# Windowed attention plus two-direction gated linear attention with output projection

A Trainium2 kernel in Tile, and a series of changes to it. Each change is traced through the code, then its result is given.

The kernel fixes its issue order while it is traced: generators yield PE times to `Sched`, which interleaves a main stream with a filler stream of dense projections and calls deferred closures once `S.pe` passes their due time. The input, laid out as eight blocks of 128 tokens, is split into the high and low parts `uh` and `ul`, and `mm3` sums three matmuls per product in PSUM. Eight pairs of attention heads run first, with rows scaled by `rs` and gates by its broadcast copy `rbc`; four gated linear attention heads follow, each with a backward pass over chunks 7 to 1 and then a forward pass over all eight. Gated results go to the DRAM tile `o_scr`, which `out_proj` and `quadrant_in` read for the output projection. Tile turns the traced order into semaphore waits and slot releases; PE, VectorE, ScalarE, GpSimd and the SP DMA queue run under those waits.

## The inputs

The reference program's inputs, by name, type and shape:

~~~text
x: float32 [1, 1024, 1024]
meta_tokens: float32 [16, 1024]
norm_g: float32 [1, 1024]
w_in: float32 [1, 1024, 7200]
w_decay_fwd: float32 [1, 16, 512]
b_decay_fwd: float32 [1, 512]
w_decay_bwd: float32 [1, 16, 512]
b_decay_bwd: float32 [1, 512]
gla_out_norm_g: float32 [1, 256]
q_norm_g: float32 [1, 64]
k_norm_g: float32 [1, 64]
rpb: float32 [1, 16, 15, 31]
meta_bias: float32 [1, 16, 16]
w_out: float32 [1, 2048, 1024]
~~~

## The kernel

This version passes the check below. Parts that the changes do not touch are left out, as marked.

~~~python
import heapq
from contextlib import ExitStack
import concourse.bass as bass
import concourse.tile as tile
from concourse import mybir
from concourse._compat import with_exitstack
F32 = mybir.dt.float32
F32R = mybir.dt.float32r
U32 = mybir.dt.uint32
AF = mybir.ActivationFunctionType
OP = mybir.AluOpType
AX = mybir.AxisListType
PSUM = bass.MemoryType.PSUM
DRAM = bass.MemoryType.DRAM
EPS = 1e-6
BIG = 1.0e30
NKB = 8
NPAIR = 8
BLK = 144
NW = 9
WARM = 12
FIRST = tuple((b, k) for k in range(8) for b in range(4))
QSCALE = 128.0 ** -0.5
PUMP_NS = (468.0, 331.0)
GV_NS = 975.0
Q_NS = 1420.0
KMT_NS = 1635.0
NAT_DONE_NS = (7200.0, 4516.0)
FIN_NS = 3688.0
ATTN_NS = 7000.0
NORM_NS = (1500.0, 2100.0)
VLOAD_NS = (1514.0, 651.0)
TAIL_NS = (3600.0, 2000.0)
PV_AT = (0.5, 0.5, 0.5, 0.5, 0.5, 0.88, 0.5, 0.5)
STEP_AT = (0.85, 2.05, 3.1, 4.2, 5.2, 5.9, 6.95, 8.0)
RUN_NS = 2700.0
BWD_NS = (1800.0, 1523.0, 1844.0, 1892.0)
PK_NS = (5400.0, 2300.0, 2300.0, 2300.0)
AT_NS = 1900.0
R_NS = 5600.0
R0_NS = 1200.0
POST_NS = (798.0, 3564.0)
DEC_NS = (3400.0, 900.0, 3100.0, 700.0, 900.0)
BWD_MORE = {(1, 4): 900.0, (3, 4): 900.0}
FWD_AT = (7, 6, 5, 4, 3)
SIG_NS = (6480.0, 10000.0, 16000.0)
GSIG_NS = (1341.0, 2056.0, 4959.0)
GSIG1_NS = 3111.0
START_AT = {
    "load": {4: 5, 5: 9, 6: 29, 7: 31},
    "rows": {0: 1, 1: 3, 2: 24, 3: 27, 4: 36, 5: 39, 6: 46, 7: 50},
    "split": {4: 31, 5: 36, 6: 42, 7: 51},
    "rstd": {0: 23, 1: 26, 2: 34, 3: 38, 4: 45, 5: 49, 6: 54, 7: 58},
    "evac": {0: 33, 1: 37, 2: 41, 3: 44, 4: 52, 5: 56, 6: 62},
    "spread": {0: 62},
}
BANKS = {0: ("pd", 2), 1: ("pd", 2), 2: ("po", 1), 3: ("pp", 2), 4: ("pp", 2), 5: ("pd", 2), 6: ("pd", 2), 7: ("po", 1)}
PUMP_AT = 6
SPREAD_NS = 9000.0
META_NS = (7000.0, 10000.0, 15000.0)
MASK_NS = 4000.0
LAG = 4
SILU_STEP = 1
WD_AT = (2, 4)
WD_NS = 5500.0
WD_LOW_NS = (300.0, 5000.0, 9000.0)
class Sched:
    def __init__(self):
        self.pe = 0.0
        self.heap = []
        self.n = 0
        self.filler = None
        self.done = set()
        self.fill = 0.0
        self.pt_free = 0.0
    def defer(self, ns, fn, late=False):
        state = []
        def once():
            if not state:
                state.append(1)
                fn()
        self.n += 1
        heapq.heappush(self.heap, (self.pe + ns, self.n, once, late))
        return once
    def adv(self, ns):
        self.pe += ns
        while self.heap and self.heap[0][0] <= self.pe:
            heapq.heappop(self.heap)[2]()
    def flush(self, late=True):
        kept = []
        while self.heap:
            e = heapq.heappop(self.heap)
            if late or not e[3]:
                e[2]()
            else:
                kept.append(e)
        self.heap = kept
    def step_filler(self):
# ... lines 99 to 102 left out
        except StopIteration:
            self.filler = None
            return False
        self.adv(c)
        self.fill += c
        return True
    def until(self, key):
        while key not in self.done:
            if not self.step_filler():
                self.flush(late=False)
                assert key in self.done, key
    def run(self, main):
        for kind, val in main:
            if kind == "w":
                self.adv(val)
            elif kind == "gap":
                t = self.pe + val
                while self.pe < t and self.step_filler():
                    pass
                if self.pe < t:
                    self.adv(t - self.pe)
            elif kind == "to":
                while self.fill < val and self.step_filler():
# ... lines 126 to 155 left out
):
    nc = tc.nc
    pe, dve, act, pool, sp = nc.tensor, nc.vector, nc.scalar, nc.gpsimd, nc.sync
    S = Sched()
    ctx.enter_context(tc.manual_schedule())
    def f32(ap):
        return ap.bitcast(F32)
    psum = ctx.enter_context(tc.tile_pool(name="psum", bufs=2, space=PSUM))
    dram = ctx.enter_context(tc.tile_pool(name="dram", bufs=1, space=DRAM))
    con = ctx.enter_context(tc.tile_pool(name="con", bufs=1))
    wp = ctx.enter_context(tc.tile_pool(name="wp", bufs=NW))
    shr = ctx.enter_context(tc.tile_pool(name="shr", bufs=4))
    upool_cm = tc.tile_pool(name="upool", bufs=1, side="right")
    upool = upool_cm.__enter__()
    o_scr = dram.tile([16, 128, 1024], F32, name="o_scr")
    v_scr = dram.tile([4, 1024, 2, 256], F32, name="v_scr")
    def ps_tile(tag, name, bufs):
        return psum.tile([128, 512], F32, tag=tag, name=name, bufs=bufs)
    def pt_tile(name, hold):
        S.pt_free = S.pe + hold
        return ps_tile("pt", name, 1)
    def pt_wait():
        if S.pt_free > S.pe:
            yield ("gap", S.pt_free - S.pe)
    ident = con.tile([128, 128], F32, name="ident")
    epsm = con.tile([128, 16], F32, name="epsm")
    ones = con.tile([128, 128], F32, name="ones")
    gT = con.tile([128, 8], F32, name="gT")
    rs = con.tile([128, 8], F32, name="rs")
    pool.memset(epsm, -0.5)
    gk_t = con.tile([128, 1], F32, name="gk_t")
    qkg_t = con.tile([128, 2], F32, name="qkg_t")
    def rstd(dst, ss, inv_n, eng_n):
        pool.tensor_scalar(dst, ss, inv_n, EPS, OP.mult, OP.add)
        pool.tensor_tensor(dst, dst, epsm[: dst.shape[0], :eng_n], OP.pow)
    gpool = [None]
    pieces = []
    def add_block(key, aps, pack=1):
        pieces.extend((key, i, pack, a) for i, a in enumerate(aps))
# ... lines 195 to 210 left out
    NRAW = 5
    def piece_dma(j):
        if j < len(pieces) and not isinstance(pieces[j][3], str):
            a = pieces[j][3]
            t = wp.tile([128, 512], F32, tag="raw", name=f"raw{j}", bufs=NRAW)
            sp.dma_start(t[:, : a.shape[1]], a)
            raw[j] = t
    def piece_split(j):
        if j < len(pieces):
            key, i, pack, a = pieces[j]
            n = 512 if isinstance(a, str) else a.shape[1]
            wh = wp.tile([128, 512], F32R, tag="wh", name=f"wh{j}")
            wl = wp.tile([128, 512], F32R, tag="wl", name=f"wl{j}")
# ... lines 224 to 242 left out
    def pump():
        assert nsplit[0] < allowed[0] or nsplit[0] >= len(pieces)
        piece_split(nsplit[0])
        nsplit[0] += 1
    def release(ns=0.0):
        allowed[0] += 1
        S.defer(ns, lambda: pump() if nsplit[0] < allowed[0] else None, late=True)
    uh = upool.tile([128, NKB, 1024], F32R, name="uh")
    ul = upool.tile([128, NKB, 1024], F32R, name="ul")
    um = upool.tile([128, NKB, 48], F32R, name="um")
    rbc = upool.tile([128, 1024], F32, name="rbc")
    na_stack = ExitStack()
    nap = na_stack.enter_context(tc.tile_pool(name="nap", bufs=1))
    K1 = [nap.tile([128, 8, BLK], F32R, name=f"K1_{a}") for a in range(2)]
    K2 = [nap.tile([128, 8, BLK], F32R, name=f"K2_{a}") for a in range(2)]
    Q2 = [[nap.tile([128, 256], F32R, name=f"Q2_{a}{e}") for e in range(2)] for a in range(2)]
    VM = nap.tile([128, 8, 128], F32, name="VM")
    kvs = [nap.tile([128, 256], F32, name=f"kvm{i}") for i in range(2)]
    xv = nap.tile([128, 8, 128], F32, tag="vnat", name="xv", bufs=2)
    kmr = nap.tile([128, 16], F32, name="kmr")
    def zt_tile(name, pool_=None):
        if pool_ is not None:
            return pool_.tile([128, 1024], F32, tag="zt2", name=name, bufs=2)
        return shr.tile([128, 1024], F32, tag="zt", name=name, bufs=3)
    def flat(t):
        return t.rearrange("p b d -> p (b d)")[:, 0:1024]
    xs, xr = {}, {}
    def x_tile(b):
        if b == 3:
            xs[b] = [rbc]
        elif b in (4, 5):
            xs[b] = [nap.tile([128, 256], F32, tag="nat", name=f"x{b}_{i}", bufs=12) for i in range(4)]
        else:
            xs[b] = [zt_tile(f"x{b}")]
    def x_load(b):
        x_tile(b)
        n = 1024 // len(xs[b])
        for i, t in enumerate(xs[b]):
            sp.dma_start(t, xt[b][:, n * i : n * i + n])
    def x_part(b, k0, k1, queue):
        fs = slice(128 * k0, 128 * k1)
        queue.dma_start(xs[b][0][:, fs], xt[b][:, fs])
    def x_rows(b):
        xr[b] = flat(VM if b % 2 else xv)
        sp.dma_start(xr[b], xn[b])
# ... lines 288 to 304 left out
    pool.memset(f32(um[:, :, 16:32]), 0.0)
    warm = ps_tile("pt", "warm", 1)
    for _ in range(WARM):
        pe.matmul(warm[:, 0:128], ones, ones, start=True, stop=True)
    def u_part(b, k):
        xk = xs[b][0][:, k * 128 : k * 128 + 128]
        ts = slice(b * 128, b * 128 + 128)
        act.activation(uh[:, k, ts], xk, AF.Copy)
        dve.tensor_tensor(ul[:, k, ts], xk, f32(uh[:, k, ts]), OP.subtract)
    def u_split(b):
# ... lines 315 to 322 left out
        for ks, x3 in parts:
            act.activation(uh[:, ks, ts], x3, AF.Copy)
        for ks, x3 in parts:
            dve.tensor_tensor(ul[:, ks, ts], x3, f32(uh[:, ks, ts]), OP.subtract)
    def u_rstd(b):
        st = nap.tile([128, 2], F32, tag="ust", name=f"ust{b}", bufs=2)
        for i in range(2):
            half = xr[b][:, 512 * i : 512 * i + 512]
            act.activation(half, half, AF.Square, accum_out=st[:, i : i + 1])
        dve.tensor_tensor(st[:, 0:1], st[:, 0:1], st[:, 1:2], OP.add)
        rstd(rs[:, b : b + 1], st[:, 0:1], 1.0 / 1024, 1)
    def u_spread(half):
        ps = ps_tile("ps", f"rb{half}", 2)
        for i in range(4):
            b = 4 * half + i
            pe.matmul(ps[:, 128 * i : 128 * i + 128], rs[:, b : b + 1].to_broadcast([128, 128]), ident, start=True, stop=True)
        act.activation(rbc[:, 512 * half : 512 * half + 512], ps, AF.Copy)
        S.adv(460)
    def u_meta():
        xm = nap.tile([128, 256], F32, tag="nat", name="xm", bufs=12)
        sq = nap.tile([128, 256], F32, tag="nat", name="sqm", bufs=12)
        sp.dma_start(xm[:, 0:128], metat)
        r = sq[:, 128:144]
        def squares():
            act.activation(sq[:, 0:128], xm[:, 0:128], AF.Square)
            dve.tensor_reduce(sq[:, 144:160], sq[:, 0:128].rearrange("p (k t) -> p t k", k=NKB), AX.X, OP.add)
        def spread():
            ps = pt_tile("ssm", 1000)
            pe.matmul(ps[:, 0:16], ones, sq[:, 144:160], start=True, stop=True)
            dve.tensor_scalar(r, ps[:, 0:16], 1.0 / 1024, EPS, OP.mult, OP.add)
            pool.tensor_tensor(r, r, epsm, OP.pow)
        def parts():
            xv3 = xm[:, 0:128].rearrange("p (k t) -> p k t", k=NKB)
            dve.tensor_tensor(xv3, xv3, r[:, None, :].to_broadcast([128, NKB, 16]), OP.mult)
            act.activation(um[:, :, 0:16], xv3, AF.Copy)
            dve.tensor_tensor(um[:, :, 32:48], xv3, f32(um[:, :, 0:16]), OP.subtract)
        for ns, fn in zip(META_NS, (squares, spread, parts)):
            S.defer(ns, fn)
    def mm3(ps, ah, al, bh, bl, start, stop, more=False):
        pe.matmul(ps, ah, bh, start=start, stop=False, skip_group_check=more)
        pe.matmul(ps, ah, bl, start=False, stop=False, skip_group_check=more)
        pe.matmul(ps, al, bh, start=False, stop=stop, skip_group_check=more)
    def first_pair(key, c1, hook):
        ps = [ps_tile(BANKS[b][0], f"pn_{key[0]}{key[1]}_{b}", BANKS[b][1]) for b in range(4)]
        for i, (b, k) in enumerate(FIRST):
            u_part(b, k)
# ... lines 369 to 375 left out
        return ps
    def natural(key, b, c0, c1, pump_last=False, hooks={}, spread=0.0, tag=("pd", 2)):
        ps = ps_tile(tag[0], f"pn_{key[0]}{key[1]}_{b}", tag[1])
        cs = slice(b * 128, b * 128 + 128)
        for k in range(NKB):
# ... lines 381 to 386 left out
            if pump_last and last:
                release(spread * k)
            yield 3 * (c1 - c0) / 2.4
        return ps
    def transposed(key, c0, evac, pump_last=False, lag=LAG, tags=(("pd", 2), ("pd", 2)), within=None):
        ps = [None, None]
        ws = slice(c0, c0 + 128)
        order = sorted([(k + lag * half, half, k) for half in range(2) for k in range(NKB)])
        for _, half, k in order:
            if within and (half, k) == (1, 2):
                within()
            if k == 0:
                ps[half] = ps_tile(tags[half][0], f"pz_{key[0]}{key[1]}_{c0}_{half}", tags[half][1])
            while (key, k) not in split:
                pump()
            wh, wl, last = split[(key, k)]
            ts = slice(half * 512, half * 512 + 512)
            mm3(ps[half], wh[:, ws], wl[:, ws], uh[:, k, ts], ul[:, k, ts], k == 0, k == NKB - 1)
            if pump_last and half == 1 and last:
                release()
            if k == NKB - 1:
                evac(ps[half], half)
            yield 648
    def meta_natural(key, c0, c1, ps):
        for k in range(NKB):
            while (key, k) not in split:
                pump()
            wh, wl, last = split[(key, k)]
            pe.matmul(ps[:48, : c1 - c0], um[:, k, :], wh[:, c0:c1], start=k == 0, stop=False)
            pe.matmul(ps[:48, : c1 - c0], um[:, k, :], wl[:, c0:c1], start=False, stop=k == NKB - 1)
        return ps
    def seq_view(ap):
        return ap.rearrange("p (r b c) -> p b r c", r=16, b=8, c=8)
    zt = {}
    def gate_evac(ps, dst, half):
        hs = slice(512 * half, 512 * half + 512)
        d = seq_view(dst)[:, 4 * half : 4 * half + 4]
        src, r = (t.rearrange("p (b r c) -> p b r c", b=4, r=16, c=8) for t in (ps, rbc[:, hs]))
        dve.tensor_tensor(d, src, r, OP.mult)
    own = ((slice(0, 64), slice(64, 128)), (slice(64, 128), slice(0, 64)))
    def hot_static(a, e):
        pool.dma_start(Q2[a][e][own[a][1]], c_hot[:, 256 * e : 256 * e + 256])
    def mask_static(a):
        pool.dma_start(K2[a][own[a][1], :, 0:128], c_mask.rearrange("p (b t) -> p b t", b=8))
# ... lines 431 to 435 left out
    def dense_na(p):
        key = ("na", p)
        vn = nap.tile([128, 8, 128], F32, tag="vnat", name=f"vnat{p}", bufs=2)
        vnat[p] = vn
        nat[p] = []
        meta = True
        c0 = 0 if p == 0 else 128
        def tile_evac(ps, b):
            sq = nap.tile([128, 256], F32, tag="sq", name=f"sq{p}_{b}", bufs=2)
            ss = nap.tile([128, 4], F32, tag="ss", name=f"ss{p}_{b}", bufs=4)
            rb = rs[:, b : b + 1]
            act.activation(sq, ps[:, 0:256], AF.Square, scale=rb)
            qk = nap.tile([128, 256], F32, tag="nat", name=f"nat{p}_{b}", bufs=12)
            act.activation(qk, ps[:, 0:256], AF.Copy, scale=rb)
            if p == 0:
                dve.tensor_scalar(vn[:, b, :], ps[:, 256:384], rb, None, OP.mult)
            else:
                act.activation(vn[:, b, :], ps[:, 256:384], AF.Copy, scale=rb)
            nat[p].append(qk)
            dve.tensor_reduce(ss, sq.rearrange("p (a d) -> p a d", a=4), AX.X, OP.add)
            rstd(ss, ss, 1.0 / 64, 4)
            def fin():
                qv = qk.rearrange("p (a d) -> p a d", a=4)
                dve.tensor_tensor(qv, qv, ss[:, :, None].to_broadcast([128, 4, 64]), OP.mult)
            S.defer(FIN_NS, fin)
        def meta_part():
            ps = meta_natural(key, c0 + 128, c0 + 384, pt_tile(f"pm_na{p}", 4500))
            kv = kvs[p % 2][0:16]
            tmp = nap.tile([128, 256], F32, tag="sq", name=f"kvt{p}", bufs=2)[0:16]
            sm = nap.tile([16, 2], F32, tag="kvs", name=f"kvs{p}", bufs=1)
            act.activation(tmp, ps[32:48, 0:256], AF.Copy)
            dve.tensor_tensor(kv, ps[0:16, 0:256], tmp, OP.add)
            act.activation(tmp[:, 0:128], kv[:, 0:128], AF.Square)
            dve.tensor_reduce(sm, tmp[:, 0:128].rearrange("p (a d) -> p a d", a=2), AX.X, OP.add)
            rstd(sm, sm, 1.0 / 64, 2)
            def fin_m():
                dve.tensor_tensor(
                    kv[:, 0:128].rearrange("p (a d) -> p a d", a=2),
                    kv[:, 0:128].rearrange("p (a d) -> p a d", a=2),
                    sm[:, :, None].to_broadcast([16, 2, 64]),
                    OP.mult,
                )
                sp.dma_start(vm_scr[p], kv[:, 128:256])
            S.defer(2200, fin_m)
            kvm[p] = kvs[p % 2]
        first, banks = {}, {}
        def at(pos):
            for kind, fn in (
                ("load", x_load), ("split", u_split), ("rows", x_rows), ("rstd", u_rstd),
                ("evac", lambda t: tile_evac(banks.pop(t), t)), ("spread", u_spread),
            ):
                for t, when in START_AT[kind].items():
                    if when == pos:
                        fn(t)
            if pos == 16:
                sp.dma_start(ident, c_ident)
                sp.dma_start(qkg_t, qkg)
                u_meta()
# ... lines 494 to 496 left out
        for b in range(8):
# ... lines 498 to 513 left out
            else:
                ps = yield from natural(
                    key, b, c0, c0 + 384, pump_last=b == 7, spread=PUMP_NS[min(p, 1)], hooks=hooks,
                    tag=BANKS[b] if p == 0 else ("pd", 2),
                )
                banks[b] = ps
            if p > 0 or b == 7:
                tile_evac(banks.pop(b), b)
            if p == 0 and b == 7:
                assert not banks
                S.defer(SPREAD_NS, lambda: u_spread(1))
                for a in range(2):
                    S.defer(MASK_NS, lambda a=a: mask_static(a))
            if meta and b >= (6 if p == 0 else 2) and (b == 6 or S.pe >= S.pt_free):
                meta = False
                meta_part()
                yield 2 * NKB * 107.0
        S.defer(NAT_DONE_NS[min(p, 1)], lambda: S.done.add(("nat", p)))
    silu, gate_rest = [], []
    def finish(steps):
        for f in steps:
            f()
    def swish(g, e, ns):
        act.activation(e, g, AF.Exp, scale=-1.0)
        return [
            S.defer(ns[0], lambda: act.activation(e, e, AF.Ln, bias=1.0)),
            S.defer(ns[1], lambda: act.activation(e, e, AF.Exp, scale=-1.0)),
        ] + [
            S.defer(ns[2] + 3000.0 * t, lambda p=p: dve.tensor_tensor(g[:, p], g[:, p], e[:, p], OP.mult))
            for t, p in enumerate((slice(0, 512), slice(512, 1024)))
        ]
    def run_silu():
        if silu:
            g = silu.pop(0)
            p, g = g
            if p < NPAIR - 1:
                e = zt_tile(f"sig{p}")
            else:
                e = flat(nap.tile([128, 8, 128], F32, tag="vnat", name=f"sig{p}", bufs=2))
            gate_rest[:] = swish(g, e, SIG_NS)
    def dense_gate(p):
        g = zt_tile(f"ng{p}")
        zt[("ng", p)] = g
        lag = {0: LAG}.get(p, 6)
        yield from transposed(("na", p + 1), 0, lambda ps, half: gate_evac(ps, g, half), pump_last=p == 7, lag=lag)
        silu.append((p, g))
        S.done.add(("gate", p))
        yield 0
    vm_scr = dram.tile([NPAIR, 16, 128], F32, name="vm_scr")
    def v_load(p):
        moves = [(VM, vnat[p]), (VM[7::8], vm_scr[p][:, None, :].to_broadcast([16, 8, 128]))]
        return [S.defer(VLOAD_NS[0] + VLOAD_NS[1] * t, lambda m=m: sp.dma_start(*m)) for t, m in enumerate(moves)]
    k_at = [0.0]
    def k_prep(p):
        kv = kvm[p]
        yield from pt_wait()
        pm = pt_tile(f"kmt{p}", KMT_NS)
        pe.transpose(pm[:, 0:16], kv[0:16, 0:128], ident[:16, :16])
        dve.tensor_scalar(kmr, pm[:, 0:16], gk_t, None, OP.mult)
        srcs = []
        for hb in range(2):
            pt = ps_tile("pp", f"kt{p}_{hb}", 2)
            for bb in range(4):
                pe.transpose(pt[:, bb * 128 : bb * 128 + 128], nat[p][4 * hb + bb][:, 128:256], ident)
            srcs.append(pt.rearrange("p (b t) -> p b t", b=4))
        yield ("w", 970)
        yield from pt_wait()
        q_prep(p, 0)
        yield ("w", 220)
        km = kmr[:, None, :].to_broadcast([128, 8, 16])
        rows = (slice(0, 64), slice(64, 128))
        for hb in range(2):
            bs = slice(4 * hb, 4 * hb + 4)
            for a in range(2):
                r = rows[a]
                act.activation(K1[a][r, bs, 0:128], srcs[hb][r], AF.Copy, scale=gk_t[r])
        for a in range(2):
            r = rows[a]
# ... lines 592 to 604 left out
    def q_prep(p, i):
        pt = pt_tile(f"qt{p}_{i}", 3100 if i == 0 else 4500)
        for bb in range(2):
            pe.transpose(pt[:, bb * 128 : bb * 128 + 128], nat[p][2 * i + bb][:, 0:128], ident)
        src = pt[:, 0:256]
        rows = (slice(0, 64), slice(64, 128))
        for a in range(2):
            q2 = Q2[a][i % 2]
            q1 = nap.tile([128, 256], F32R, tag=f"Q1_{a}", name=f"Q1_{p}{a}{i}", bufs=2)
            act.activation(q2[rows[a]], src[rows[a]], AF.Copy)
            Q1[a, i % 2] = (q1, q2)
        def rest():
            for a in range(2):
                r, o = rows[a], rows[1 - a]
                q1, q2 = Q1[a, i % 2]
                dve.tensor_tensor(q1[o], src[r], f32(q2[r]), OP.subtract)
                if i == 0:
                    dve.tensor_copy(q1[r], f32(q2[r]))
                else:
                    pool.tensor_scalar(q1[r], f32(q2[r]), 1.0, 0.0, OP.mult, OP.add)
        Q1["rest"] = S.defer(0 if i == 0 else Q_NS, rest)
    wt = {}
    def wt_load(head):
        if head < 16:
            t = nap.tile([128, 416], F32, tag="wt", name=f"wt{head}", bufs=3)
            sp.dma_start(t, wtab[head])
            wt[head] = t
    def span(u):
        return (0 if u == 0 else u - 1), (272 if u in (0, 7) else 416)
    def qk(p, u, a):
        ps = ps_tile("ps", f"s{p}{u}{a}", 2)
        b0, n = span(u)
        q1, q2 = Q1[a, u // 2 % 2]
        qs = slice(u % 2 * 128, u % 2 * 128 + 128)
        k1, k2 = (t[a].rearrange("p b t -> p (b t)")[:, b0 * BLK : b0 * BLK + n] for t in (K1, K2))
        pe.matmul(ps[:, :n], q1[:, qs], k1, start=True, stop=False)
        pe.matmul(ps[:, :n], q2[:, qs], k2, start=False, stop=True)
        return ps
    NAT_NS = 8 * 3 * NKB * 160.0 + 2 * NKB * 107.0
    GATE_NS = 2 * NKB * 648.0
    GLA_NS = 4 * NKB * 648.0 + 2 * NKB * 62.0 + 2 * NKB * 120.0 + 8 * 3 * NKB * 120.0
    po = {}
    def softmax(p, u):
        n = span(u)[1]
        off = 144 if u == 0 else 0
        sm = nap.tile([128, 8], F32, tag="sm", name=f"sm{p}{u}", bufs=3)
        Ps, norms = [], []
        Q1["rest"]()
        for a in range(2):
            ps = qk(p, u, a)
            P = nap.tile([128, 432], F32, tag="P", name=f"P{p}{u}{a}", bufs=6)
# ... lines 656 to 670 left out
        def norm(a):
            s = sm[:, a : a + 1]
            r = sm[:, 6 + a : 7 + a]
            dve.reciprocal(r, s)
            loc = Ps[a][1]
            dve.tensor_scalar(loc, loc, r, None, OP.mult)
        return Ps, [S.defer(NORM_NS[0], lambda: norm(0)), S.defer(NORM_NS[1], lambda: norm(1))]
    def transposes(p, u, Ps, norm):
        ch = ((0, 128), (144, 128), (128, 128) if u in (0, 7) else (288, 128))
        PT = []
        for a in range(2):
# ... lines 682 to 685 left out
            t = nap.tile([128, 384], F32, tag="PT", name=f"PT{p}{u}{a}", bufs=8)
# ... lines 687 to 715 left out
        def turn():
            p, u, *rest = wait.pop(0)
            done.append((p, u, transposes(p, u, *rest)))
        def gather():
            while done:
                pv(*done.pop(0))
# ... lines 722 to 766 left out
    G = {}
    def dense_gz(h):
# ... lines 769 to 771 left out
        km = shr.tile([16, 256], F32, tag="gkm", name=f"gkm{h}", bufs=2)
        def meta_part():
            ps = meta_natural(key, 128, 256, ps_tile("pp", f"pkm{h}", 2))
            act.activation(km[:, 0:128], ps[0:16, 0:128], AF.Copy)
            act.activation(km[:, 128:256], ps[32:48, 0:128], AF.Copy)
            pool.tensor_tensor(km[:, 0:128], km[:, 0:128], km[:, 128:256], OP.add)
# ... lines 778 to 784 left out
    rst = shr.tile([128, 9, 32], F32, tag="rst", name="rst", bufs=1)
    def r_static():
        RS = G["RS"]
        pool.memset(f32(RS[96:128]), -1.0)
    def r_prep():
        RS = G["RS"]
# ... lines 791 to 798 left out
        def dst(j, q):
            rows = RS[32 * j : 32 * j + 32]
            return rows[:, 1024:1040] if q == 2 else seq_view(rows[:, 0:1024])[:, 4 * q : 4 * q + 4]
# ... lines 802 to 808 left out
    def gv_tile(h, name, dt=F32R):
        if h == 0:
            return [nap.tile([128, 256], dt, tag="nat", name=f"{name}_{i}", bufs=12) for i in range(2)]
        t = gpool[0].tile([128, 512], dt, tag="gvst", name=name, bufs=2)
        return [t[:, 0:256], t[:, 256:512]]
    def dense_gv(h):
        key = ("gv", h)
        n = 288 if h == 0 else 256
        def meta_part():
            ps = meta_natural(key, 0, n, ps_tile("pp", f"pm_gv{h}", 2))
            vm = shr.tile([16, 256], F32, tag="gvm", name=f"gvm{h}", bufs=2)
# ... lines 820 to 841 left out
    def dense_gg(h, between=None):
        key = ("gg", h)
        g = gpool[0].tile([128, 2, 1024], F32, tag="gt", name=f"gt{h}")
# ... lines 845 to 853 left out
    def gla_static():
        gp = gpool[0]
        G["RS"] = gp.tile([128, 1040], F32R, name="RS")
        r_static()
        G["hm"] = gp.tile([128, 8, 128], F32, name="hm")
        G["gn"] = gp.tile([128, 256], F32, name="gn")
        G["tri"] = gp.tile([128, 2, 128], F32, name="tri")
# ... lines 861 to 864 left out
    def wd_load(d):
        G["wst"] = [nap.tile([128, 384], F32, tag="PT", name=f"wdst{d}{i}", bufs=8) for i in range(2)]
        for i, st in enumerate(G["wst"]):
            cs = slice(256 * i, 256 * i + 256)
            for j in range(3):
                sp.dma_start(st[32 * j : 32 * j + 32, 0:256], wdec[d][:, cs])
            sp.dma_start(st[96:98, 0:256], bdec[d : d + 1, cs].to_broadcast([2, 256]))
# ... lines 872 to 874 left out
        def part(i):
            st = G["wst"][i][:, 0:256]
            return st, w[:, 256 * i : 256 * i + 256]
        def high(i):
            st, v = part(i)
            act.activation(v[0:98], st[0:98], AF.Copy)
        def low(i):
            st, v = part(i)
            dve.tensor_tensor(v[64:96], st[64:96], f32(v[64:96]), OP.subtract)
        def low_bias(i):
            st, v = part(i)
            dve.scalar_tensor_tensor(v[96:98], f32(v[96:98]), ident[96:98, 97:98], st[96:98], OP.mult, OP.subtract)
# ... lines 887 to 889 left out
    def decay_static():
        G["wd"] = [con.tile([128, 512], F32R, name=f"wd{d}") for d in range(2)]
    T16 = 1.0 / 16.0
    GG_NS = 4 * NKB * 648.0
    SEG_NS = [GG_NS + GLA_NS] * 3 + [GG_NS + 2 * 16 * 4 * 648.0]
    def gla(h):
# ... lines 896 to 901 left out
        vx = shr.tile([128, 2, 512], F32R, tag="zt", name=f"vx{h}", bufs=3)
        vy = gp.tile([128, 6, 512], F32R, tag="v", name=f"v{h}")
# ... lines 904 to 906 left out
        def v(n):
            t = vx[:, n] if n < 2 else vy[:, n - 2]
            return t[:, 0:256], t[:, 256:512]
        hs = slice(h * 128, h * 128 + 128)
        Qs, Ks, cs, am = [None, None], [None, None], [None, None], [None, None]
        mt = gp.tile([128, 64], F32, tag="mt", name=f"mt{h}")
        ma, mm_, mg = mt[:, 0:16], mt[:, 16:32], mt[:, 32:48]
        def decay_pe(d):
            a = gp.tile([128, 1024], F32, tag="ga", name=f"ga{h}{d}", bufs=2)
            m = gp.tile([128, 1024], F32, tag="gm", name=f"gm{h}{d}", bufs=2)
# ... lines 917 to 925 left out
        def decay_ln(a):
            act.activation(a, a, AF.Exp, scale=-1.0)
            act.activation(a, a, AF.Ln, bias=1.0)
        def decay_sub(d):
            a, m, pss = am[d]
            for half in range(2):
                es = slice(half * 512, half * 512 + 512)
                dve.scalar_tensor_tensor(m[:, es], pss[half], 0.0, a[:, es], OP.min, OP.subtract)
        def decay_scan(d):
            a, m, _ = am[d]
            s_in, s_out = (m[:, ::-1], a[:, ::-1]) if d else (m, a)
            dve.tensor_tensor_scan(s_out, hm.rearrange("p n t -> p (n t)"), s_in, 0.0, OP.mult, OP.add)
        def decay_mid(d):
# ... lines 939 to 941 left out
            mid, last = (63, 127) if d == 0 else (64, 0)
            dve.tensor_tensor(mv, av, av[:, :, mid : mid + 1].to_broadcast([128, 8, 128]), OP.subtract)
            c = gp.tile([128, 8], F32, tag=f"c{d}", name=f"c{h}{d}")
            dve.tensor_copy(c, av[:, :, mid])
# ... lines 946 to 950 left out
        def decay_exp(d, part):
            if part == 0:
                act.activation(cs[d], cs[d], AF.Exp, scale=T16)
                act.activation(Ks[d], Qs[d], AF.Exp, scale=-T16)
            else:
                act.activation(Qs[d], Qs[d], AF.Exp, scale=T16)
        def decay_mul(d, part):
            if part == 0:
                dve.scalar_tensor_tensor(Ks[d], Ks[d], QSCALE, k, OP.mult, OP.mult)
            else:
                dve.tensor_tensor(Qs[d], Qs[d], q, OP.mult)
        decay_pe(1)
        yield ("w", 460)
        yield ("gap", DEC_NS[0])
        yield from pt_wait()
        pm = pt_tile(f"pdm{h}", 6000)
        pe.matmul(pm[:, 0:16], wd[0][:, hs], RS[:, 1024:1040], start=True, stop=True)
        act.activation(ma, pm[:, 0:16], AF.Abs)
        decay_ln(ma)
        decay_sub(1)
        decay_scan(1)
        decay_mid(1)
        yield ("gap", DEC_NS[1])
        decay_pe(0)
        yield ("w", 500)
        yield ("gap", DEC_NS[2])
        decay_exp(1, 0)
        decay_exp(1, 1)
        dve.scalar_tensor_tensor(mm_, pm[:, 0:16], 0.0, ma, OP.min, OP.subtract)
        dve.tensor_tensor_scan(mg, ones[:, 0:16], mm_, 0.0, OP.mult, OP.add)
        dve.tensor_scalar(mt[:, 48:49], mg[:, 15:16], T16, None, OP.mult)
        yield ("gap", DEC_NS[3])
        decay_sub(0)
        yield ("gap", DEC_NS[4])
        decay_mul(1, 0)
        decay_mul(1, 1)
        act.activation(ma, mg, AF.Exp, scale=-T16, bias=mt[:, 48:49])
        yield ("gap", PK_NS[h])
        fwd = [
            lambda: decay_scan(0),
# ... lines 991 to 994 left out
        ]
        def forward_prep(n):
            for at, fn in zip(FWD_AT, fwd):
                if at == n:
                    fn()
        sf0 = gp.tile([128, 256], F32, tag="tf", name=f"sm{h}", bufs=2)
        SB = gp.tile([128, 7, 256], F32, tag="SB", name=f"SB{h}")
        def state(d, n):
            ns = slice(n * 128, n * 128 + 128)
            pt = ps_tile(("pp", "ps")[d], f"pk{h}{d}{n}", 2)
            pe.transpose(pt[:, 0:128], Ks[d][:, ns], ident)
            kn = gp.tile([128, 2, 128], F32R, tag="kn", name=f"kn{h}{d}{n}", bufs=2)
            act.activation(kn[:, 0], pt[:, 0:128], AF.Copy)
            dve.tensor_tensor(kn[:, 1], pt[:, 0:128], f32(kn[:, 0]), OP.subtract)
            def u():
                ps = ps_tile("pp", f"pu{h}{d}{n}", 2)
                mm3(ps[:, 0:256], kn[:, 0], kn[:, 1], *v(n), True, True)
                return ps
            return u
        second = []
        def gates():
            gate_rest[:] = swish(gts[h][:, 0], q, GSIG_NS)
            second.append(S.defer(GSIG1_NS, lambda: gate_rest.extend(swish(gts[h][:, 1], k, GSIG_NS))))
        nxt = state(1, 7)
        yield ("w", 107)
        for n in range(7, 0, -1):
            u = nxt
            yield ("gap", BWD_NS[h] + BWD_MORE.get((h, n), 0.0))
            if n > 1:
                nxt = state(1, n - 1)
            forward_prep(n)
            ps = u()
            yield ("w", 430)
            if n < 7:
                T = gp.tile([128, 256], F32, tag="tb", name=f"tb{h}{n}", bufs=1)
                dve.tensor_tensor(T, ps[:, 0:256], SB[:, n], OP.add)
                dve.tensor_scalar(SB[:, n - 1], T, cs[1][:, n - 1 : n], None, OP.mult)
            else:
                dve.tensor_scalar(SB[:, n - 1], ps[:, 0:256], cs[1][:, n - 1 : n], None, OP.mult)
            if n == 5:
                yield from pt_wait()
                pt = pt_tile(f"pkt{h}", 1200)
                pe.transpose(pt[:16, 0:128], ma, ident)
                kn_m = gp.tile([16, 128], F32, tag="kmn", name=f"kmn{h}")
                dve.scalar_tensor_tensor(kn_m, pt[:16, 0:128], QSCALE, km[:, 0:128], OP.mult, OP.mult)
            if n == 2 and ("gg", h) in S.done:
                gates()
            if n == 3:
                yield from pt_wait()
                ps = pt_tile(f"pum{h}", 1200)
                pe.matmul(ps[:, 0:256], kn_m, vm, start=True, stop=True)
                dve.tensor_scalar(sf0, ps[:, 0:256], cs[0][:, 0:1], None, OP.mult)
        if not second:
            yield ("need", ("gg", h))
            gates()
        SF = sf0
# ... lines 1051 to 1053 left out
        def post(n, po):
            st = gp.tile([128, 2], F32, tag="post", name=f"post{h}{n}", bufs=2)
            on = gp.tile([128, 256], F32, tag="on", name=f"on{h}{n}", bufs=2)
            act.activation(on, po[:, 0:256], AF.Square, accum_out=st[:, 0:1])
            rstd(st[:, 1:2], st[:, 0:1], 1.0 / 256, 1)
            def p1():
                dve.scalar_tensor_tensor(on, po[:, 0:256], st[:, 1:2], G["gn"], OP.mult, OP.mult)
            def p2():
# ... lines 1062 to 1065 left out
                for f in range(2):
                    pe.transpose(pt[:, f * 128 : f * 128 + 128], on[:, f * 128 : f * 128 + 128], ident)
                og = gp.tile([128, 2, 128], F32, tag="og", name=f"og{h}{n}", bufs=1)
                dve.tensor_tensor(
                    og, pt[:, 0:256].rearrange("p (f t) -> p f t", f=2), gt[:, :, n * 128 : n * 128 + 128], OP.mult
                )
                sp.dma_start(o_scr[2 * h : 2 * h + 2, :, n * 128 : n * 128 + 128].rearrange("f p t -> p f t"), og)
            f1 = S.defer(POST_NS[0], p1)
            return f1, S.defer(POST_NS[1], p2)
        pend = None
        nxt = state(0, 0)
        yield ("w", 107)
        for n in range(8):
            ns = slice(n * 128, n * 128 + 128)
            u = nxt
            pa = ps_tile("ps", f"pa{h}{n}", 2)
            for d in range(2):
                pe.matmul(pa[:, d * 128 : d * 128 + 128], Ks[d][:, ns], Qs[d][:, ns], start=True, stop=True)
            at = gp.tile([128, 128], F32, tag="at", name=f"at{h}{n}")
            dve.tensor_tensor(at, pa[:, 128:256], G["tri"][:, 0], OP.mult)
            dve.copy_predicated(at, G["tri"][:, 1].bitcast(U32), pa[:, 0:128])
            ah = gp.tile([128, 2, 128], F32R, tag="ah", name=f"ah{h}{n}", bufs=1)
# ... lines 1088 to 1090 left out
            if pend is not None:
                pend[0]()
            po = ps_tile("ps", f"po{h}{n}", 2) if n % 2 else ps_tile("po", f"po{h}{n}", 1)
            pe.matmul(po[:, 0:256], Qs[0][:, ns], SF, start=True, stop=False)
            if n < 7:
                pe.matmul(po[:, 0:256], Qs[1][:, ns], SB[:, n], start=False, stop=False)
            if u is not None:
                ps = u()
                T = gp.tile([128, 256], F32, tag="tb", name=f"tf{h}{n}", bufs=1)
                dve.tensor_tensor(T, ps[:, 0:256], SF, OP.add)
                SF = gp.tile([128, 256], F32, tag="tf", name=f"sf{h}{n}", bufs=2)
                dve.tensor_scalar(SF, T, cs[0][:, n + 1 : n + 2], None, OP.mult)
            yield ("w", 1290 if n < 7 else 430)
            yield ("gap", (AT_NS if h < 3 else 2500.0) if n < 7 else 700.0)
            mm3(po[:, 0:256], ah[:, 0], ah[:, 1], *v(n), False, True)
            if pend is not None:
                yield from pt_wait()
                pend[1]()
            pend = post(n, po)
            nxt = state(0, n + 1) if n < 6 else None
            yield ("w", 540)
            yield ("to", f1 + (f2 - f1) * (n + 1) / 8)
        yield from pt_wait()
# ... lines 1114 to 1116 left out
    R = {}
    def out_proj():
        ld = {}
        def load(j):
            if j < len(steps):
                g, n = steps[j]
                if j < 2:
                    t = gpool[0].tile([128, 4, 128], F32, tag="gvst", name=f"oin{g}_{n}", bufs=2)
                else:
                    t = op[0].tile([128, 4, 128], F32, tag="oin", name=f"oin{g}_{n}", bufs=3)
                sp.dma_start(t, o_scr[4 * g : 4 * g + 4, :, n * 128 : n * 128 + 128].rearrange("f p t -> p f t"))
                ld[j] = t
        def x_in(n):
            if n < 8:
                acc[n] = zt_tile("acc0") if n == 0 else op[0].tile([128, 1024], F32, name=f"acc{n}")
                sp.dma_start(acc[n], x[n * 128 : n * 128 + 128])
        def halves(j):
            if j < len(steps):
                g, n = steps[j]
                t = ld.pop(j)
                if j == 0:
                    o = shr.tile([128, 2, 4, 128], F32R, tag="zt", name=f"oh{g}_{n}", bufs=3)
                else:
                    o = op[0].tile([128, 2, 4, 128], F32R, tag="oh", name=f"oh{g}_{n}", bufs=3)
                oh[j], ol[j] = o[:, 0], o[:, 1]
                act.activation(oh[j], t, AF.Copy)
                dve.tensor_tensor(ol[j], t, f32(oh[j]), OP.subtract)
        for j in range(2):
# ... lines 1145 to 1148 left out
        op.append(ostack.enter_context(tc.tile_pool(name="op", bufs=1, side="right")))
# ... lines 1150 to 1152 left out
        for j, (g, n) in enumerate(steps):
# ... lines 1154 to 1157 left out
            if j == 9:
                wsum["T"] = op[0].tile([128, 4, 512], F32, name="T")
# ... lines 1160 to 1162 left out
            for f in range(2):
                if (j, f) == (0, 1):
                    halves(1)
                ps = ps_tile("pd", f"pout{g}_{n}_{f}", 2)
                for k in range(4):
                    wh, wl = weights(("o", g), 4 * f + k)
# ... lines 1169 to 1174 left out
            if j == 10:
                for q in (11, 12):
                    R[q] = op[0].tile([128, 4, 512], F32, name=f"r{q}")
# ... lines 1178 to 1183 left out
    def weights(key, i):
        while (key, i) not in split:
            pump()
        return split[(key, i)][:2]
    def w_block(g, f):
        return w_o[4 * g : 4 * g + 4, f].rearrange("k p c -> p k c")
    def out_tiles(tp):
        for q in (22, 21, "s1", "s2"):
            R[q] = tp.tile([128, 4, 512], F32, name=f"r{q}")
        wsum["U"] = tp.tile([128, 4, 512], F32, name="U")
        op.append(tp)
        V.extend(tp.tile([128, 512], F32, name=f"V{n}") for n in range(4))
    def rv(q, n):
        return R[q][:, :, 128 * n : 128 * n + 128]
    def quadrant_in(q, n):
        h, g = q // 10 - 1, q % 10 - 1
        ts = slice(512 * h + 128 * n, 512 * h + 128 * n + 128)
        sp.dma_start(rv(q, n), o_scr[4 * g : 4 * g + 4, :, ts].rearrange("f p t -> p f t"))
    left = (11, 12, "s1", 12, "s2", 21, 22)
    opnd, V = {}, []
    def operand(m, n):
        t = rv(left[m], n)
        if m < 2:
            o = op[0].tile([128, 2, 4, 128], F32R, tag="oh", name=f"lf{m}_{n}", bufs=3)
        else:
            o = op[1].tile([128, 2, 4, 128], F32R, tag="lf", name=f"lf{m}_{n}", bufs=5)
# ... lines 1210 to 1216 left out
    def out_last():
        sums = {"s1": ("s1", 21, 22), "s2": ("s2", 11, "s1"), "s4": (12, 12, "s2"), "s3": (21, 21, 11)}
        def add(s, n):
            d, a, b = (rv(q, n) for q in sums[s])
            dve.tensor_tensor(d, a, b, OP.subtract)
        def quad(q, n):
            return acc[n + 4 * (q // 10 - 1)][:, 512 * (q % 10 - 1) : 512 * (q % 10)]
        def plus(q, n, src, sign=OP.add, store=False):
            a = quad(q, n)
            dve.tensor_tensor(a, a, src, sign)
            if store:
                put(q, n)
        def put(q, n):
            b = n + 4 * (q // 10 - 1)
            sp.dma_start(out[b * 128 : b * 128 + 128, 512 * (q % 10 - 1) : 512 * (q % 10)], quad(q, n))
        X, Y = {}, {}
# ... lines 1233 to 1263 left out
        for j in range(28):
# ... lines 1265 to 1267 left out
            P = X if m in (0, 1, 4) else Y
# ... lines 1269 to 1300 left out
    def fill_na():
        for p in range(NPAIR):
            yield from dense_na(p)
            yield from dense_gate(p)
        yield from dense_gz(0)
        yield from dense_gv(0)
# ... lines 1307 to 1313 left out
    gpool[0] = gstack.enter_context(tc.tile_pool(name="gp", bufs=1))
    gla_static()
    def fill_gla():
        for h in range(4):
            if h < 3:
                yield from dense_gg(h)
                yield from dense_gz(h + 1)
                yield from dense_gv(h + 1)
        yield from out_proj()
# ... lines 1323 to 1329 left out
    out_tiles(ostack.enter_context(tc.tile_pool(name="tp", bufs=1)))
# ... lines 1331 to 1334 left out
_INS = [
# ... lines 1336 to 1338 left out
def _layout(i):
# ... lines 1340 to 1342 left out
    L = {}
# ... lines 1344 to 1361 left out
    def pack(t):
        return t.reshape(4, 2, 128, 256).transpose(0, 2, 1, 3).reshape(4, 128, 512)
# ... lines 1364 to 1376 left out
    L["qkg"] = np.stack([np.tile(a[n][0], 2) for n in ("q_norm_g", "k_norm_g")], axis=1)
# ... lines 1378 to 1414 left out
def kernel(**inputs):
# ... lines 1416 to 1421 left out
    for name in _INS:
        arr = _np.ascontiguousarray(lay[name])
        arrays[f"in_{name}_dram"] = arr
        args.append(nc.dram_tensor(f"in_{name}_dram", arr.shape, mybir.dt.from_np(arr.dtype), kind="ExternalInput").ap())
    args.append(nc.dram_tensor("out_0_dram", (1024, 1024), F32, kind="ExternalOutput").ap())
# ... lines 1427 to 1431 left out
~~~

## The check

Each version is built for the chip and then run in the instruction-level simulator with its race detector on. The run must end, and the outputs must be finite and agree with the reference within bounds. A version can fail by a data race (a PSUM bank conflict among them), a semaphore race, a deadlock, NaN or inf, wrong values, a read of memory that it has not written, or a refusal by the build. The simulator fills memory that was never written with NaN and refuses most reads of bytes that still belong to an earlier tile. Tile gives a tile its slot at its first write; tiles of one tag take their slots in the order in which the code first writes them, while other ready work may be reordered; a deadlock over slots is found when the kernel is built.

## Change 1, to the kernel above

~~~diff
--- before.py
+++ after.py
@@ -1101,7 +1101,7 @@
                 SF = gp.tile([128, 256], F32, tag="tf", name=f"sf{h}{n}", bufs=2)
                 dve.tensor_scalar(SF, T, cs[0][:, n + 1 : n + 2], None, OP.mult)
             yield ("w", 1290 if n < 7 else 430)
-            yield ("gap", (AT_NS if h < 3 else 2500.0) if n < 7 else 700.0)
+            yield ("gap", AT_NS if n < 7 else 700.0)
             mm3(po[:, 0:256], ah[:, 0], ah[:, 1], *v(n), False, True)
             if pend is not None:
                 yield from pt_wait()
~~~

This change gives the last GLA head the same AT_NS gap of 1900 before the closing mm3 of each forward step but the last, where it had 2500. Two things are to be checked: whether every load of o_scr issued from out_proj follows the post store of the block it reads, and whether p1 has read each po before its PSUM slot is first written again.

For head 3, p2 stores block n into rows 6 and 7 of `o_scr`; `quadrant_in(12, n)` loads rows 4 to 7 of that block. The loads of `out_proj` are issued by filler steps. A "gap" issues nothing itself: it runs filler until `S.pe` has moved by 1900 instead of 2500, and `yield ("to", f1 + (f2 - f1) * (n + 1) / 8)` then fills to the same mark. So at every point of head 3 the filler stands no further ahead than in the kernel above, whose loads follow their stores. p2 stays due 3564 ns after post, and `pend[1]()` forces it in the next iteration. No load overtakes a store, and Tile makes each load wait on the tracked tile.

An even n puts po in tag "po" with one slot, an odd n in "ps" with two. `pend[0]()` stands above the next `po = ps_tile(`, so p1 of block n is issued before `po` of n+1 and before `pa` of n+2. `pa` of n+1 can take the slot of `pa` n, already read by `copy_predicated`. Each reader precedes the rewrite.

Verdict: it passes the check.

Result: the version passed the check.

## Change 2, on top of change 1

~~~diff
--- before.py
+++ after.py
@@ -41,7 +41,6 @@
 R0_NS = 1200.0
 POST_NS = (798.0, 3564.0)
 DEC_NS = (3400.0, 900.0, 3100.0, 700.0, 900.0)
-BWD_MORE = {(1, 4): 900.0, (3, 4): 900.0}
 FWD_AT = (7, 6, 5, 4, 3)
 SIG_NS = (6480.0, 10000.0, 16000.0)
 GSIG_NS = (1341.0, 2056.0, 4959.0)
@@ -56,8 +55,8 @@
 }
 BANKS = {0: ("pd", 2), 1: ("pd", 2), 2: ("po", 1), 3: ("pp", 2), 4: ("pp", 2), 5: ("pd", 2), 6: ("pd", 2), 7: ("po", 1)}
 PUMP_AT = 6
-SPREAD_NS = 9000.0
-META_NS = (7000.0, 10000.0, 15000.0)
+LS_NS = (376.0, 9817.0, 2715.0, 3855.0)
+META_NS = (8524.0, 12455.0, 15000.0)
 MASK_NS = 4000.0
 LAG = 4
 SILU_STEP = 1
@@ -331,13 +330,11 @@
             act.activation(half, half, AF.Square, accum_out=st[:, i : i + 1])
         dve.tensor_tensor(st[:, 0:1], st[:, 0:1], st[:, 1:2], OP.add)
         rstd(rs[:, b : b + 1], st[:, 0:1], 1.0 / 1024, 1)
-    def u_spread(half):
-        ps = ps_tile("ps", f"rb{half}", 2)
-        for i in range(4):
-            b = 4 * half + i
-            pe.matmul(ps[:, 128 * i : 128 * i + 128], rs[:, b : b + 1].to_broadcast([128, 128]), ident, start=True, stop=True)
-        act.activation(rbc[:, 512 * half : 512 * half + 512], ps, AF.Copy)
-        S.adv(460)
+    def u_spread(b):
+        ps = ps_tile("ps", f"rb{b}", 2)
+        pe.matmul(ps[:, 0:128], rs[:, b : b + 1].to_broadcast([128, 128]), ident, start=True, stop=True)
+        act.activation(rbc[:, b * 128 : b * 128 + 128], ps[:, 0:128], AF.Copy)
+        S.adv(220)
     def u_meta():
         xm = nap.tile([128, 256], F32, tag="nat", name="xm", bufs=12)
         sq = nap.tile([128, 256], F32, tag="nat", name="sqm", bufs=12)
@@ -521,7 +518,8 @@
                 tile_evac(banks.pop(b), b)
             if p == 0 and b == 7:
                 assert not banks
-                S.defer(SPREAD_NS, lambda: u_spread(1))
+                for i in range(4):
+                    S.defer(LS_NS[i], lambda i=i: u_spread(4 + i))
                 for a in range(2):
                     S.defer(MASK_NS, lambda a=a: mask_static(a))
             if meta and b >= (6 if p == 0 else 2) and (b == 6 or S.pe >= S.pt_free):
@@ -1019,10 +1017,9 @@
         yield ("w", 107)
         for n in range(7, 0, -1):
             u = nxt
-            yield ("gap", BWD_NS[h] + BWD_MORE.get((h, n), 0.0))
+            yield ("gap", BWD_NS[h])
             if n > 1:
                 nxt = state(1, n - 1)
-            forward_prep(n)
             ps = u()
             yield ("w", 430)
             if n < 7:
@@ -1031,6 +1028,7 @@
                 dve.tensor_scalar(SB[:, n - 1], T, cs[1][:, n - 1 : n], None, OP.mult)
             else:
                 dve.tensor_scalar(SB[:, n - 1], ps[:, 0:256], cs[1][:, n - 1 : n], None, OP.mult)
+            forward_prep(n)
             if n == 5:
                 yield from pt_wait()
                 pt = pt_tile(f"pkt{h}", 1200)
~~~

This change replaces the two half-width u_spread calls with per-block ones, the deferred four at new times, shifts META_NS, drops BWD_MORE, and calls forward_prep after the SB write. Two things are to be checked: whether all columns of rbc that gate_evac reads are written before it, and whether fwd has produced cs[0] before sf0 uses it and finished with q and k before gates overwrites them.

`xs[b] = [rbc]` for b == 3, so after the load rbc holds the 1024 columns of x block 3. The new u_spread(b) overwrites only `rbc[:, b * 128 : b * 128 + 128]`. The deferred loop calls it with `4 + i`, blocks 4 to 7. at(pos) calls it for the keys of `"spread": {0: 62}`, which is block 0 alone; that table still has the entry meant for a half. Five of eight blocks receive rstd values, and columns 128 to 511 keep raw x. For half 0, gate_evac multiplies by `rbc[:, hs]` with hs = 0:512, so gates of tokens in blocks 1, 2 and 3 are scaled by features of block 3. These bytes were written and are finite, so no wait, slot or memory rule objects.

`zip(FWD_AT, fwd)` runs each entry once, at n = 7 down to 3. forward_prep(3) stands above `if n == 3:`, where sf0 reads cs[0], and gates() first runs at n == 2, after q and k are used. That place holds. The wrongly scaled gates carry through to the output as wrong numbers.

Verdict: it gives wrong values.

Result: the version gave wrong values.

~~~text
output 0 (1, 1024, 1024): relative error 9.017e-01 (under 2e-2 is asked for); farthest at (0, 413, 244): 63.72267532348633 for -43.78404998779297
~~~

## Change 3, to the kernel above

~~~diff
--- before.py
+++ after.py
@@ -41,7 +41,6 @@
 R0_NS = 1200.0
 POST_NS = (798.0, 3564.0)
 DEC_NS = (3400.0, 900.0, 3100.0, 700.0, 900.0)
-BWD_MORE = {(1, 4): 900.0, (3, 4): 900.0}
 FWD_AT = (7, 6, 5, 4, 3)
 SIG_NS = (6480.0, 10000.0, 16000.0)
 GSIG_NS = (1341.0, 2056.0, 4959.0)
@@ -52,12 +51,12 @@
     "split": {4: 31, 5: 36, 6: 42, 7: 51},
     "rstd": {0: 23, 1: 26, 2: 34, 3: 38, 4: 45, 5: 49, 6: 54, 7: 58},
     "evac": {0: 33, 1: 37, 2: 41, 3: 44, 4: 52, 5: 56, 6: 62},
-    "spread": {0: 62},
+    "spread": {0: 47, 1: 63, 2: 57, 3: 59},
 }
 BANKS = {0: ("pd", 2), 1: ("pd", 2), 2: ("po", 1), 3: ("pp", 2), 4: ("pp", 2), 5: ("pd", 2), 6: ("pd", 2), 7: ("po", 1)}
 PUMP_AT = 6
-SPREAD_NS = 9000.0
-META_NS = (7000.0, 10000.0, 15000.0)
+LS_NS = (376.0, 9817.0, 2715.0, 3855.0)
+META_NS = (8524.0, 12455.0, 15000.0)
 MASK_NS = 4000.0
 LAG = 4
 SILU_STEP = 1
@@ -331,13 +330,11 @@
             act.activation(half, half, AF.Square, accum_out=st[:, i : i + 1])
         dve.tensor_tensor(st[:, 0:1], st[:, 0:1], st[:, 1:2], OP.add)
         rstd(rs[:, b : b + 1], st[:, 0:1], 1.0 / 1024, 1)
-    def u_spread(half):
-        ps = ps_tile("ps", f"rb{half}", 2)
-        for i in range(4):
-            b = 4 * half + i
-            pe.matmul(ps[:, 128 * i : 128 * i + 128], rs[:, b : b + 1].to_broadcast([128, 128]), ident, start=True, stop=True)
-        act.activation(rbc[:, 512 * half : 512 * half + 512], ps, AF.Copy)
-        S.adv(460)
+    def u_spread(b):
+        ps = ps_tile("ps", f"rb{b}", 2)
+        pe.matmul(ps[:, 0:128], rs[:, b : b + 1].to_broadcast([128, 128]), ident, start=True, stop=True)
+        act.activation(rbc[:, b * 128 : b * 128 + 128], ps[:, 0:128], AF.Copy)
+        S.adv(220)
     def u_meta():
         xm = nap.tile([128, 256], F32, tag="nat", name="xm", bufs=12)
         sq = nap.tile([128, 256], F32, tag="nat", name="sqm", bufs=12)
@@ -521,7 +518,8 @@
                 tile_evac(banks.pop(b), b)
             if p == 0 and b == 7:
                 assert not banks
-                S.defer(SPREAD_NS, lambda: u_spread(1))
+                for i in range(4):
+                    S.defer(LS_NS[i], lambda i=i: u_spread(4 + i))
                 for a in range(2):
                     S.defer(MASK_NS, lambda a=a: mask_static(a))
             if meta and b >= (6 if p == 0 else 2) and (b == 6 or S.pe >= S.pt_free):
@@ -1019,10 +1017,9 @@
         yield ("w", 107)
         for n in range(7, 0, -1):
             u = nxt
-            yield ("gap", BWD_NS[h] + BWD_MORE.get((h, n), 0.0))
+            yield ("gap", BWD_NS[h])
             if n > 1:
                 nxt = state(1, n - 1)
-            forward_prep(n)
             ps = u()
             yield ("w", 430)
             if n < 7:
@@ -1031,6 +1028,7 @@
                 dve.tensor_scalar(SB[:, n - 1], T, cs[1][:, n - 1 : n], None, OP.mult)
             else:
                 dve.tensor_scalar(SB[:, n - 1], ps[:, 0:256], cs[1][:, n - 1 : n], None, OP.mult)
+            forward_prep(n)
             if n == 5:
                 yield from pt_wait()
                 pt = pt_tile(f"pkt{h}", 1200)
~~~

This change issues u_spread once per block at new times, shifts META_NS, removes BWD_MORE and its extra gaps, and moves forward_prep below the SB write. Two things are to be checked: whether u_spread writes each block of rbc after u_part has read x block 3 there and before gate_evac, and whether the decay steps in fwd precede every reader of cs[0], Ks[0] and Qs[0].

u_part reads rbc as x block 3 in the 32 FIRST steps, positions 0 to 31 of 64. Blocks 0, 2, 3, 1 are spread at 47, 57, 59, 63, after their u_rstd at 23, 34, 38, 26, so these writes follow the reads and precede dense_gate(0), which reads them for half 0. Blocks 4 to 7 are deferred by 376, 9817, 2715 and 3855 ns. With lag 4, half 1 is evacuated in the sixteenth step of transposed, after fifteen yields of 648: 9720 ns. The spreads of blocks 4, 6 and 7 add `S.adv(220)` each, so `S.pe` has moved at least 9720 + 660 = 10380, past 9817, and block 5 is spread before that step.

`zip(FWD_AT, fwd)` runs the decay steps once each at n = 7 to 3. forward_prep(3) stands above `if n == 3:`, where sf0 reads cs[0]. Ks[0] is read by `state(0, 0)` and Qs[0] by the forward loop, both after the backward loop. gates() overwrites q and k from n == 2 on, and `yield ("need", ("gg", h))` still covers a gate not yet done.

Verdict: it passes the check.

Result: the version passed the check.

## Change 4, on top of change 3

~~~diff
--- before.py
+++ after.py
@@ -1099,7 +1099,7 @@
                 SF = gp.tile([128, 256], F32, tag="tf", name=f"sf{h}{n}", bufs=2)
                 dve.tensor_scalar(SF, T, cs[0][:, n + 1 : n + 2], None, OP.mult)
             yield ("w", 1290 if n < 7 else 430)
-            yield ("gap", (AT_NS if h < 3 else 2500.0) if n < 7 else 700.0)
+            yield ("gap", AT_NS if n < 7 else 700.0)
             mm3(po[:, 0:256], ah[:, 0], ah[:, 1], *v(n), False, True)
             if pend is not None:
                 yield from pt_wait()
~~~

This change drops the separate 2500 ns gap of the last GLA head, so that all heads wait AT_NS before mm3 on ah. Two things are to be checked: whether p1 and p2 of each post run in an order that frees po and the pt tile for their next writers, and whether out_proj issues its o_scr loads only after the stores they depend on.

post(n) issues the Square of po at once and defers p1 by 798 and p2 by 3564 ns. `pend[0]()` forces p1 above the next `po = ps_tile(`; `pend[1]()` forces p2 after mm3, and `once` makes a second call empty. So p1 precedes p2, which transposes the `on` that p1 wrote. An even po has the single "po" slot, rewritten at n+2; an odd one has a "ps" slot, while `pa` of n+1 can use that of `pa` n. p1 is issued ahead of either rewrite. p2 fills pt and reads it into og within one call, so the next writer of that tag finds its reader already issued.

In head 3 the o_scr loads are issued by filler steps. The gap of 1900 runs no more filler before mm3 than 2500, and the following "to" fills to an unchanged mark. Filler is therefore nowhere further ahead than in the version it starts from, where loads follow stores. Up to block 5, p2 falls due at 540 + 540 + 1290 + 1194 ns, inside 1900, even when "to" adds nothing; `pend[1]()` forces that of block 6. The stores stay first, and Tile orders each load after them.

Verdict: it passes the check.

Result: the version passed the check.
